# A change to a kernel

A Trainium2 kernel in raw Bass. Each change is traced through the code before it is run; then its result is given, and at the end why.

## The inputs

From the reference program:

~~~python
D_MODEL = 1024
BATCH = 1
SEQ = 512
DEPTH = 1
DSA_PATTERNS = ((128, 1), (512, 4), (2048, 16))
DSA_GROUPS = 3
DSA_HEADS = 8
DSA_HEAD_DIM = 64
DSA_WIDTH = DSA_HEADS * DSA_HEAD_DIM
DSA_BLOCK = 128
ROPE_THETA = 10000.0
GDN_HEADS = 8
GDN_KEY_DIM = 64
GDN_VAL_DIM = 64
GDN_K_WIDTH = GDN_HEADS * GDN_KEY_DIM
GDN_V_WIDTH = GDN_HEADS * GDN_VAL_DIM
GDN_CONV = 4
GDN_CHUNK = 64
NORM_EPS = 1e-6
IN_SIZES = (
    DSA_GROUPS * 3 * DSA_WIDTH,
    DSA_WIDTH,
    2 * GDN_K_WIDTH + GDN_V_WIDTH,
    GDN_V_WIDTH,
    GDN_HEADS,
    GDN_HEADS,
    D_MODEL,
    D_MODEL,
)
IN_WIDTH = sum(IN_SIZES)
GRID_W = 64
CTX_LEN = 256
HEAD_DIM = D_MODEL // 16
A_HEADS = 4
B_HEADS = 4
C_HEADS = 8
A_WIDTH = A_HEADS * HEAD_DIM
B_WIDTH = B_HEADS * HEAD_DIM
C_WIDTH = C_HEADS * HEAD_DIM
MIX_WIDTH = A_WIDTH + B_WIDTH + C_WIDTH
HGRN_CHUNK = 16
HGRN_F_FLOOR = 1e-20
RWKV_W_RANK = 64
RWKV_A_RANK = 64
RWKV_G_RANK = 128
RWKV_LN_EPS = 64e-5
NA_WIN_ROWS = 8
NA_WIN_COLS = 16
def setup_inputs(seed=0):
    out = dict(first_inputs(seed))
    for name, value in second_inputs(seed + 1).items():
        if name != "x":
            out[name + "_2"] = value
    return out
def setup_inputs(seed=0):
    import zlib
    import numpy as np
    out = dict(_drawn_inputs(seed))
    spreads = {}
    factors = {'gdn_norm_w': 3.034,
     'ctx_2': 13.748,
     'norm1_gain_2': 8.0,
     'norm2_gain_2': 37.808,
     'b_ada_2': 2.973,
     'hgrn_gn_gain_2': 64.0,
     'rwkv_w_up_2': 30.384,
     'rwkv_a0_2': 8.0,
     'rwkv_kk_scale_2': 200.0,
     'rwkv_k_a_2': 8.0,
     'rwkv_ln_gain_2': 200.0,
     'rwkv_ln_bias_2': 200.0,
     'na_q_gain_2': 64.0,
     'na_k_gain_2': 64.0,
     'na_rpb_2': 200.0,
     'b_router_group_2': 64.0,
     'b_router_expert_2': 64.0,
     'c_ctx_2': 6.438,
     'rwkv_w0_2': 8.0}
    for name, (base, spread) in spreads.items():
        noise = np.random.default_rng([zlib.crc32(name.encode()), seed]).standard_normal(out[name].shape)
        drawn = base * np.exp(spread * noise) if base else spread * noise
        out[name] = jnp.asarray(drawn.astype(out[name].dtype))
    for name, factor in factors.items():
        out[name] = (out[name] * factor).astype(out[name].dtype)
    return out
~~~

## The kernel

This version passes the check below. Parts that the changes do not touch are left out, as marked.

~~~python
import math
from contextlib import ExitStack
import numpy as np
import concourse.bass as bass
from concourse import mybir
F32 = mybir.dt.float32
ALU = mybir.AluOpType
ACT = mybir.ActivationFunctionType
AX = mybir.AxisListType
P = 128
S = 512
CTX = 256
# ... lines 13 to 34 left out
        self.eng, self.sem, self.n = eng, sem, 0
# ... lines 36 to 54 left out
        s.sem = dict(zip(names, self.handles))
# ... lines 56 to 110 left out
        self.before = [max((b for b in range(g) if self.slot[b] == self.slot[g]), default=None) for g in range(len(tiles))]
# ... lines 112 to 137 left out
class Pairs:
    SEMS = ["halved", "folded", "prod", "copied", "added"]
    def __init__(self, nc, K, at, source, folds, banks, plain=0, ready=None):
        self.nc, self.K, self.at, self.source, self.folds, self.banks, self.plain, self.ready = nc, K, at, source, folds, banks, plain, ready
# ... lines 142 to 145 left out
    def copies(self, q):
        return 2 * min(q, self.plain) + 4 * self.before(q)
    @staticmethod
    def halve(eng, ns, sem, x, y, done=0):
# ... lines 150 to 161 left out
    def fold(self, eng, ns, sem, q):
        if q < self.plain:
            return
        ws, g = self.K.stream, self.at(q)
# ... lines 166 to 189 left out
    def multiply(self, eng, sem, q, halved=(0, 0, 0, 0)):
        nc, ws, g = self.nc, self.K.stream, self.at(q)
# ... lines 192 to 195 left out
        if q < self.plain:
            for i in range(2):
                eng.wait_ge(*ws.arrived(g + i))
                if q >= 2 - i:
                    eng.wait_ge(sem["copied"], self.copies(q - 1 + i))
# ... lines 201 to 208 left out
        folded, prod, copied, added = 4 * self.before(q), 5 * self.before(q), self.copies(q), 3 * self.before(q)
# ... lines 210 to 218 left out
        if q >= 2:
            eng.wait_ge(sem["copied"], self.copies(q - 1))
# ... lines 221 to 225 left out
        if 0 < q <= self.plain:
            eng.wait_ge(sem["copied"], copied)
        elif q:
            eng.wait_ge(sem["added"], added)
# ... lines 230 to 233 left out
        eng.wait_ge(sem["copied"], copied + 1)
# ... lines 235 to 240 left out
        eng.wait_ge(sem["copied"], copied + 3)
# ... lines 242 to 247 left out
        eng.wait_ge(sem["added"], added + 2)
        product("X", own(1, 1), diffs(3), False).then_inc(used, 1)
    def part(self, eng, sem, q, i):
        at, prod = self.at(q), 5 * self.before(q)
        eng.wait_ge(*((sem["prod"], prod + 1), (sem["prod"], prod + 2), (sem["prod"], prod + 3), (self.K.stream.used, at + 2))[i])
        return self.bank(q, "XYXX"[i])[:, :CTX], (0, 1, 0, 1)[i], slice(0, CTX) if i in (0, 3) else slice(CTX, S)
    def more(self, eng, sem, q, i):
        at, prod, copied = self.at(q), 5 * self.before(q), self.copies(q)
        eng.wait_ge(*((self.K.stream.used, at + 1), (sem["prod"], prod + 4), (sem["prod"], prod + 5))[i])
        eng.wait_ge(sem["copied"], copied + i + 1)
        return self.bank(q, "ZXY"[i])[:, :CTX], (0, 1, 0)[i], slice(0, CTX) if i == 0 else slice(CTX, S)
    def copy(self, eng, sem, q, i, raw, shape=None, unit=1):
        if q < self.plain:
            if i % 2 == 0:
                eng.wait_ge(self.K.stream.used, self.at(q) + i // 2 + 1)
                self.nc.scalar.activation(raw(i // 2), self.bank(q, "XY"[i // 2]), ACT.Copy).then_inc(sem["copied"], 1)
# ... lines 264 to 266 left out
        self.nc.scalar.activation(to, ps, ACT.Copy).then_inc(sem["copied"], 1)
    def add(self, eng, sem, q, i, raw, shape=None, unit=1):
# ... lines 269 to 272 left out
        self.nc.vector.tensor_tensor(to, ps, to, ALU.add).then_inc(sem["added"], 1)
    def context_bank(self, q, i):
        return self.bank(q, "Z")[:, :CTX] if q < self.plain and i else self.bank(q + 1, "X")[:, i * CTX:(i + 1) * CTX]
    def context(self, eng, sem, q, i, x):
        ws, g = self.K.stream, self.at(q) + i
# ... lines 278 to 281 left out
    def whole(self, eng, sem, q, i):
        if q < self.plain:
            eng.wait_ge(sem["copied"], self.copies(q) + i + 1)
        else:
            eng.wait_ge(sem["added"], 3 * self.before(q) + 3 - i)
            if i == 1:
                eng.wait_ge(sem["copied"], self.copies(q) + 4)
# ... lines 289 to 293 left out
        after = next(g, None)
# ... lines 295 to 322 left out
def projection(nc, K, h, tiles, banks, emptied=None, free=None, by_vector=False):
    n, first, ws = len(tiles), K.stream.take(len(tiles)), K.stream
    def place(t, out):
        bank, at, width = out[0], out[1], out[2]
# ... lines 327 to 390 left out
def first_norm(nc, K, x, h, cos, sin, scratch, pieces, consts, late, sums):
    n = len(pieces)
    rate, acc, square = scratch[:, 0], scratch[:, 1], scratch[:, 2:4]
    def sync(eng, sem):
        yield 0.0
        stream = K.stream
        eng.dma_start(K.vecs[:], consts["vecs"]).then_inc(sem["vecs"], 16)
        for i, (to, of) in enumerate(pieces):
            eng.dma_start(to, of).then_inc(sem[f"x{i}"], 16)
            if i == 0:
                stream.request(eng, 0)
# ... lines 402 to 404 left out
        for g in range(1, stream.N + 1):
            stream.request(eng, g)
# ... lines 407 to 410 left out
    def scalar(eng, sem):
        yield 0.0
        eng.preload_act_table_set(LOG_EXP)
        for k in range(KD):
            if k % (KD // n) == 0:
                eng.wait_ge(sem[f"x{k * n // KD}"], 16)
            if k >= 3:
                eng.wait_ge(sem["added"], k - 2)
# ... lines 419 to 424 left out
    def tensor(eng, sem):
        yield 1.5 / 24 * 168 / 281
        eng.wait_ge(sem["const"], 16)
        eng.wait_ge(sem["added"], KD - 1)
        nc.tensor.matmul(K.psum[:, sums], K.ones, acc, start=True, stop=True).then_inc(sem["summed"], 1)
    def vector(eng, sem):
        yield 0.0
        eng.wait_ge(sem["vecs"], 16)
        for k in range(KD):
            eng.wait_ge(sem["squared"], k + 1)
            nc.vector.tensor_scalar(x[:, k], x[:, k], K.vec_norm[:, k:k + 1], None, ALU.mult).then_inc(K.weighted, 1)
            if k >= 1:
                if k >= 2:
                    eng.wait_ge(sem["added"], k - 1)
                nc.vector.tensor_tensor(acc, acc, square[:, k % 2], ALU.add).then_inc(sem["added"], 1)
# ... lines 440 to 447 left out
    return Program(["vecs", "const", "tables", "late", "squared", "added", "summed", "rooted"] + [f"x{i}" for i in range(n)],
# ... lines 449 to 454 left out
def context_norm(nc, K, a, ctx, square, out, gain, shift, bank):
# ... lines 456 to 469 left out
    def tensor(eng, sem):
        for k in range(KD):
            yield 0.32 + 0.03 * k
            eng.wait_ge(sem["squared"], k + 1)
            nc.tensor.matmul(K.psum[:, bank, :CTX], K.ones, square[:, k % 2], start=(k == 0), stop=(k == KD - 1)).then_inc(sem["used"], 1)
# ... lines 475 to 514 left out
def token_rows(nc, K, x, h_tok, pre, gain, gain_row, count1, weights):
    NB, HALF = 4, KD // 2
    bank = lambda g: (0, 2, 3, 5)[g % NB]
# ... lines 518 to 528 left out
    def tensor(eng, sem):
        yield 0.0
        for g in range(len(groups) + 2):
            if g >= NB:
                eng.wait_ge(sem["copied"], g - NB + 1)
            for k in range(HALF):
                to = K.psum[:, bank(g), k * P:(k + 1) * P]
                if g < len(groups):
                    t, h = groups[g]
                    m = nc.tensor.transpose(to, x[:, h * HALF + k, t * P:(t + 1) * P], K.ident)
                else:
                    at = (g - len(groups)) * HALF + k
                    m = nc.tensor.matmul(to, gain[:, at:at + 1].broadcast_to([P, P]), K.ident, start=True, stop=True)
            m.then_inc(sem["turned"], 1)
    def scalar(eng, sem):
        yield 0.0
        for g in range(len(groups) + 2):
# ... lines 546 to 551 left out
            m.then_inc(sem["copied"], 1)
    return Program(["turned", "copied"], sync=sync, gpsimd=gpsimd, tensor=tensor, scalar=scalar)
def roped(nc, K, h, out, cos, sin, diffs, folds, raws, banks):
    n, quarter, ws = 12, HD // 2, K.stream
    first = ws.take(2 * n)
    two = Pairs(nc, K, lambda q: first + 2 * q, lambda q: (h, diffs), folds, banks, plain=1, ready=K.weighted)
# ... lines 558 to 621 left out
def values(nc, K, h, v, z, banks, diffs, folds):
    ws, parts, groups = K.stream, KD // 2, 3
    n, nz = parts * groups, 4
    first = ws.take(n + nz)
    two = Pairs(nc, K, lambda q: first + n + 2 * q, lambda q: (h, diffs), folds, banks)
# ... lines 627 to 707 left out
def attention(nc, K, items, ready, s_sb, pt_sb, stat, take, sbanks, tbanks, mbank):
# ... lines 709 to 722 left out
    def tensor(eng, sem):
# ... lines 724 to 731 left out
        def turn(p, side):
            for c, (par, j0, n, who) in enumerate(chunks_of[p], first[p]):
# ... lines 734 to 739 left out
                for j in range(n):
                    m = nc.tensor.transpose(K.psum[:, tbanks[c % 2], j * P:(j + 1) * P],
                                            s_sb[:, p % 2, par, (j0 + j) * P:(j0 + j + 1) * P], K.ident[:])
                m.then_inc(sem["turned"], 1)
        def mix(p):
# ... lines 745 to 755 left out
            for par in range(2):
                m = nc.tensor.matmul(K.psum[par * HD:(par + 1) * HD, mbank, P:2 * P], inv[:, p % 2, par:par + 1].broadcast_to([P, HD]),
                                     K.ident[:], start=True, stop=True)
# ... lines 759 to 843 left out
def dilated_attention(nc, K, sb, qk, v, window, causal, far, stat, gated):
# ... lines 845 to 852 left out
    with Stage(nc, "dsa", "scored", "masked", "lowered", "exped", "turned", "copied_act", "copied_dve", "mixed", "taken") as st:
        sem = st.sem
        def copied(eng, u):
            eng.wait_ge(sem[("copied_act", "copied_dve")[u % 2]], u // 2 + 1)
        @st.block.tensor
        def _(pe):
# ... lines 859 to 871 left out
            def turn(u):
                pe.wait_ge(sem["exped"], 2 * u + 2)
                if u >= 2:
                    copied(pe, u - 2)
                for par in range(2):
                    for j in range(keys(u)):
                        at = (2 * par + j) * P
                        ins = nc.tensor.transpose(K.psum[:, 4 + u % 2, at:at + P], s_sb[:, u % 3, par, j * P:(j + 1) * P], K.ident[:])
                ins.then_inc(sem["turned"], 1)
            def mix(u):
                m, which, t = units[u]
                copied(pe, u)
# ... lines 884 to 950 left out
def dilated_join(nc, K, z, order, far, stat, far_stat, gated, banks):
    low, den = stat[:, 0], stat[:, 1]
    cols = lambda x: x.rearrange("p t h -> p (t h)")
    def tensor(eng, sem):
# ... lines 955 to 961 left out
        for m in range(4):
# ... lines 963 to 967 left out
            for which in range(2):
                for t in range(TT):
                    for par in range(2):
                        weight = stat[:, 0, which, t, 2 * m + par:2 * m + par + 1]
                        ins = nc.tensor.matmul(K.psum[par * HD:(par + 1) * HD, banks[2 * (m % 2) + which], t * P:(t + 1) * P],
                                               weight.broadcast_to([P, HD]), K.ident, start=True, stop=True)
# ... lines 974 to 986 left out
        near, both = cols(low[:, 0]), cols(low[:, 1])
# ... lines 988 to 1011 left out
def first_block(nc, K, a, x1):
# ... lines 1013 to 1016 left out
    K.stream.extra = sb("wring4", [P, KD * P])[:]
    K.gdn_gain = sb("gdn_gain", [P, S])
# ... lines 1019 to 1050 left out
    K.vecs2, K.rows2, K.reset = sb("vecs2", [P, N_VECS2]), sb("rows2", [P, 768]), sb("reset", [P, T2])
# ... lines 1052 to 1056 left out
    K.cond, K.b_ada, K.norm1, K.norm2 = take(16), take(48), take(8), take(8)
    K.hlb, K.mu, K.rw, K.na_gain, K.desc, K.eps_ln = take(8), take(9), take(18), take(2), take(8), take(1)
    K.count, K.one_row = take(SLOTS), take(N_EXP)
    K.mod, K.gains = sb("mod", [P, 48, 2]), sb("gains", [P, 3, KD])
def second_inputs(nc, K):
    K.far, K.inputs = ExitStack(), ExitStack()
    K.nqkv = [K.far.enter_context(nc.sbuf_tensor(n, shape, F32, side="right"))
              for n, shape in (("n_q", [P, 4, S]), ("n_k", [P, 4, T2]), ("n_v", [P, NCH, 512]))]
    K.h2 = K.inputs.enter_context(nc.sbuf_tensor("h2", [P, KD, T2], F32, side="right"))
ADA_GROUPS, ADA_PARTS, ADA_SLOTS = 3, 4, 4
def merge_first(nc, K, h, gated, merged, gates, other, banks):
    n, ws = 2 * KD, K.stream
# ... lines 1069 to 1102 left out
def merge_stage(nc, K, a, h, x1, spare, gatedB, merged):
# ... lines 1104 to 1109 left out
    after = {}
    for part in range(n_parts):
        after.setdefault(2 * KD * part // n_parts + 1, []).append(part)
    n, ws = 2 * KD, K.stream
    first = ws.take(n)
    sources = [(x, quarters(sb(name, [P, 4, nk // 2, CTX]))) for x, name, nk in ((h, "m_diffs", KD), (gatedB, "m_diffsB", 4))]
    two = Pairs(nc, K, lambda q: first + 2 * q, lambda q: sources[q % 2], sb("m_folds", [P, 4, KD // 2 * P]), range(4), plain=1)
    raw = lambda q: lambda i: spare[:, 2 * (q % 2) + i]
    banks = 4
    with Stage(nc, "merge", "gated", "taken", "v", *two.SEMS, *[f"ada{j}" for j in range(ADA_SLOTS)],
               "vecs", "zero", "silud", "used", "adapted", "turned", "modded") as st:
        sem = st.sem
# ... lines 1122 to 1142 left out
        def _(pe):
# ... lines 1144 to 1156 left out
            def turn(g):
# ... lines 1158 to 1160 left out
                for q in range(4):
                    m = nc.tensor.transpose(K.psum[:, banks + 1, q * P:(q + 1) * P], out[:, g % 2, q * P:(q + 1) * P], K.ident[:])
# ... lines 1163 to 1231 left out
def out_project(nc, K, src, x, gain, banks, sums, buffers, diffs, folds):
    n, ws = KD // 2, K.stream
    first, acc, square = ws.take(KD), buffers[:, 0:2], buffers[:, 2:4]
    two = Pairs(nc, K, lambda q: first + 2 * q, lambda q: (src, diffs), folds, banks, plain=1)
# ... lines 1236 to 1240 left out
    def tensor(eng, sem):
# ... lines 1242 to 1245 left out
        for i in range(2):
            nc.tensor.matmul(K.psum[:, sums[i]], K.ones, acc[:, i], start=True, stop=False)
        for i in range(2):
            eng.wait_ge(sem["squared"], 2 * (KD - 1) + i + 1)
            nc.tensor.matmul(K.psum[:, sums[i]], K.ones, square[:, i], start=False, stop=True)
    def vector(eng, sem):
# ... lines 1252 to 1257 left out
        def part(q, i):
            ps, tile, cols = two.part(eng, sem, q, i)
            to = x[:, 2 * q + tile, cols]
            nc.vector.tensor_tensor(to, ps, to, ALU.add).then_inc(sem["copied"], 1)
        def more(q, i):
            ps, tile, cols = two.more(eng, sem, q, i)
            to = x[:, 2 * q + tile, cols]
            nc.vector.tensor_tensor(to, ps, to, ALU.add).then_inc(sem["added"], 1)
# ... lines 1266 to 1269 left out
        for i in range(2):
            yield (0.5 * i + 0.55) / n
            eng.wait_ge(ws.used, first + i + 1)
            nc.vector.tensor_tensor(x[:, i], two.bank(0, "XY"[i]), x[:, i], ALU.add).then_inc(sem["copied"], 1)
# ... lines 1274 to 1304 left out
def early_project(nc, K, a, ring, mix_h, mix_n, x, gain, tiles, banks):
# ... lines 1306 to 1314 left out
    def tensor(eng, sem):
# ... lines 1316 to 1327 left out
        stream(nc, K, banks[n % 2], 4)
# ... lines 1329 to 1349 left out
def last_project(nc, K, a, wide, mix_r, x, gain, mixed, weights, pre, loads):
    acc, raw, n_lg = K.rstd[:, 1], K.rstd[:, 0], N_LOGITS + 1
    side = lambda x: slice(x * HD, x * HD + n_lg)
    bank = lambda t: (0, 2, 5, 6)[t % 4]
# ... lines 1354 to 1360 left out
    def tensor(eng, sem):
# ... lines 1362 to 1379 left out
        eng.wait_ge(sem["added"], KD - 2)
        nc.tensor.matmul(K.psum[side(0), LOGITS], pre.last, acc, start=False, stop=True)
# ... lines 1382 to 1389 left out
    def gpsimd(eng, sem):
# ... lines 1391 to 1398 left out
        nc.gpsimd.tensor_tensor(pre.pairs, K.ident[:, 0:n_lg], K.ident[:, HD:HD + n_lg], ALU.add).then_inc(sem["paired"], 1)
# ... lines 1400 to 1402 left out
    def vector(eng, sem):
        def add(t):
            eng.wait_ge(sem["squared"], t + 1)
            if t >= 2:
                eng.wait_ge(sem["added"], t - 1)
            nc.vector.tensor_tensor(acc, acc, K.tmp[:, t % 2], ALU.add).then_inc(sem["added"], 1)
# ... lines 1409 to 1414 left out
                nc.vector.tensor_tensor(pre.base, K.psum[:, 1, :N_LOGITS], pre.br, ALU.add)
            if t >= 2:
                add(t - 1)
        eng.wait_ge(sem["paired"], 2)
        eng.wait_ge(sem["logits"], 1)
        nc.vector.tensor_copy(raw[side(1)], K.psum[side(1), LOGITS]).then_inc(sem["lifted_too"], 1)
    def scalar(eng, sem):
        yield 1.0
        for t in range(KD):
            eng.wait_ge(sem["taken"], t + 1)
            if t >= 3:
                eng.wait_ge(sem["added"], t - 2)
            nc.scalar.activation(acc if t == 0 else K.tmp[:, t % 2], x[:, t], ACT.Square).then_inc(sem["squared"], 1)
        eng.wait_ge(sem["paired"], 2)
        eng.wait_ge(sem["logits"], 1)
        nc.scalar.activation(raw[side(0)], K.psum[side(0), LOGITS], ACT.Copy).then_inc(sem["lifted"], 1)
        eng.wait_ge(sem["back"], 1)
        nc.scalar.activation(pre.rate, K.psum[:, BACK, 0:TT * n_lg].rearrange("p (t n) -> p t n", n=n_lg)[:, :, N_LOGITS], ACT.Ln,
                             scale=1.0 / D, bias=K.eps).then_inc(sem["rooted"], 1)
        eng.wait_ge(sem["rooted"], 1)
        nc.scalar.activation(pre.rate, pre.rate, ACT.Exp, scale=-0.5)
    return Program(["loaded", "small", "zeroed", "gained", "shifted", "done", "taken", "squared", "added", "logits", "lifted", "lifted_too", "paired", "back", "rooted"],
                   sync=sync, gpsimd=gpsimd, tensor=tensor, vector=vector, scalar=scalar)
def over_heads(ap, n=HD):
    shape = list(ap.shape) + [n]
    return ap.unsqueeze(len(ap.shape)).broadcast_to(shape)
def over_rows(ap, n):
    return ap.unsqueeze(1).broadcast_to([ap.shape[0], n] + list(ap.shape[1:]))
def beats(nc, K, bank, n):
    for i in range(n):
# ... lines 1445 to 1451 stand in the diff
SEED, FIRST_LEVEL, PRELUDE = 8, 3, 0.4
def invert(nc, K, at, xt, n_batch, early, work, lanes, banks, seeds, seed_banks, apart):
    btw, xw, yw = work
    late = HD - early
    eh, lh = slice(early, early + HD), slice(late, late + HD)
    halves = (slice(0, HD), slice(HD, P))
    upper = early > 0
    top = LEVELS - 1
    levels = range(FIRST_LEVEL, LEVELS)
    groups = n_batch // lanes
    steps = [(lanes * g + lane, lv, lane) for g in range(groups) for lv in levels for lane in range(lanes)]
    assert groups == 2
    lots = 2 if apart else 1
    n_it = 4 * n_batch // lots
    rows = range(SEED - 2, -1, -1) if upper else range(1, SEED)
    per_bank = S // (n_it * SEED)
    by_pool = lanes if apart else 2
    eye, own = K.levelc[:, 7, 0:SEED], K.levelc[:, 6]
    def masked(s):
        return sum(lv < top for b, lv, lane in steps[:s + 1])
    def row(g, i):
        bank = K.psum[:, seed_banks[2 * g + i // per_bank]]
        return bank[:, i % per_bank * n_it * SEED:(i % per_bank + 1) * n_it * SEED].rearrange("p (n c) -> p n c", c=SEED)
    def of_group(x, g):
        return x[:, g * n_it:(g + 1) * n_it]
    total, pre = len(steps), PRELUDE
    def when(x):
        return pre + (1 - pre) * min(1.0, x / total)
    def gpsimd(eng, sem):
        yield 0.0
        nc.gpsimd.tensor_copy(seeds.x[:], over_rows(eye, lots * n_it)).then_inc(sem["eyed"], 1)
        for lane in range(lanes - by_pool, lanes):
            ins = nc.gpsimd.tensor_tensor(yw[:, lane], at[:, lanes + lane, :, 0], over_rows(own, 4), ALU.mult)
        ins.then_inc(sem["cut"], 1)
        for s, (b, lv, lane) in enumerate(steps):
# ... lines 1487 to 1494 left out
            nc.gpsimd.tensor_tensor(btw[:, lane], at[:, b, :, 0], over_rows(mask, 4), ALU.mult).then_inc(sem["between"], 1)
    def tensor(eng, sem):
# ... lines 1497 to 1506 left out
                for h in halves:
                    if lv < top - 1 or h == eh:
                        m = nc.tensor.matmul(bank[h, 0, i], xw[h, lane, 1, i], yw[h, lane, i], start=True, stop=True)
                if lv < top - 1:
                    continue
                for h in halves:
                    m = nc.tensor.matmul(bank[h, 1, i], yw[h, lane, i], xw[h, lane, 1, i], start=True, stop=True)
            m.then_inc(sem["xy"], 1)
        def lay(g):
            eng.wait_ge(sem["cut0"], 1)
            if g == 1 or not apart:
                eng.wait_ge(sem["cut"], 1)
            for n, (x, lane, i) in enumerate((x, lane, i) for x in ((btw, yw)[g:g + 1] if apart else (btw, yw)) for lane in range(lanes) for i in range(4)):
                for h in halves:
                    m = nc.tensor.matmul(row(g, SEED - 1)[h, n], x[h, lane, i], eye[h], start=True, stop=True)
            m.then_inc(sem["laid"], 1)
        def spread(g):
            eng.wait_ge(sem["packed"], g + 1)
            for i, r in enumerate(rows):
                m = nc.tensor.matmul(row(g, i), seeds.rep[:, r], of_group(seeds.own, g), start=True, stop=True)
            m.then_inc(sem["spread"], 1)
        yield 0.2 * pre
        if apart:
            stream(nc, K, banks[0], 3)
        lay(0)
        if apart:
            stream(nc, K, banks[0], 1)
        yield 0.3 * pre
        spread(0)
        if apart:
# ... lines 1537 to 1543 stand in the diff
                eng.wait_ge(sem["between"], masked(s))
            if lv == FIRST_LEVEL:
                eng.wait_ge(sem["begun"], b + 1)
            if s >= lanes:
                eng.wait_ge(sem["updated"], s - lanes + 1)
            if s >= 2:
                eng.wait_ge(sem["ycopied"], s - 1)
            bank = K.psum[:, banks[s % 2], :4 * HD].rearrange("p (i n) -> p i n", i=4)
            for i in range(4):
                if lv == top:
                    m = nc.tensor.matmul(bank[lh, i], at[eh, b, i, 1], xw[eh, lane, 0, i], start=True, stop=True)
                    continue
                for h in halves:
                    m = nc.tensor.matmul(bank[h, i], btw[h, lane, i], xw[h, lane, 0, i], start=True, stop=True)
            m.then_inc(sem["y"], 1)
            yield when(s + 0.5)
            if s >= 1:
                products(s - 1)
        products(total - 1)
        if apart:
            stream(nc, K, banks[(total - 1) % 2], 2)
    def scalar(eng, sem):
        yield 0.0
        nc.scalar.activation(xt[lh, :, :, eh], own[lh].unsqueeze(1).unsqueeze(1).broadcast_to([HD, n_batch, 4, HD]), ACT.Copy, scale=0.0)
        for s, (b, lv, lane) in enumerate(steps):
            yield when(s + 0.5)
            eng.wait_ge(sem["y"], s + 1)
            if s == 0:
                eng.wait_ge(sem["laid"], lots)
            if s >= lanes:
# ... lines 1574 to 1576 left out
    def vector(eng, sem):
# ... lines 1578 to 1581 left out
        def pack(g):
            eng.wait_ge(sem["laid"], g + 1)
            nc.vector.tensor_tensor(of_group(seeds.own, g), row(g, SEED - 1), over_rows(eye, n_it), ALU.subtract).then_inc(sem["packed"], 1)
# ... lines 1585 to 1593 left out
        def begin(s):
# ... lines 1595 to 1600 left out
            link(nc.vector.tensor_tensor(wide(xw[:, lane, 1]), seed, wide(over_rows(own, 4)), ALU.mult))
# ... lines 1602 to 1641 left out
def invert_stage(nc, K, name, at, xt, n_batch, early, work, seeds, lanes=4):
# ... lines 1643 to 1645 left out
def head_norm(nc, K, x, nt, nh, gain, square, stat, bias=None, eps=None, ready=None):
# ... lines 1647 to 1673 left out
def head_norm_stage(nc, K, name, x, nt, nh, gain, square, stat, bias=None, eps=None):
    weave(nc, name, head_norm(nc, K, x, nt, nh, gain, square, stat, bias, eps))
def rms(nc, K, tiles, n, gains, mean, banks, after=2.5, early=1.0):
# ... lines 1677 to 1739 left out
def gdn_logs(nc, K, ba, g, beta, g_scr):
    x, y = g_scr[:, 0].rearrange("p (t h) -> p t h", h=8), g_scr[:, 1].rearrange("p (t h) -> p t h", h=8)
    def vector(eng, sem):
        link = Chain(eng, sem["v"])
        yield 0.0
        link(nc.vector.tensor_tensor(x, ba[:, :, 8:16], over_rows(K.dt_bias, TT), ALU.add))
        nc.vector.tensor_tensor(y, ba[:, :, 8:16], over_rows(K.dt_bias, TT), ALU.add).then_inc(sem["x0"], 1)
# ... lines 1747 to 1754 left out
        link(nc.vector.tensor_tensor(g[:], x, over_rows(K.a_log, TT), ALU.mult))
# ... lines 1756 to 1769 left out
def gdn_rows(nc, K, g, beta, g_scr, Gt, wide, qkv, q_e, kb_e, row_e, banks):
# ... lines 1771 to 1775 left out
    def tensor(eng, sem):
# ... lines 1777 to 1780 left out
        nc.tensor.matmul(K.psum[:, banks[0], 32:64], K.ones, gf, start=True, stop=True).then_inc(sem["sums"], 1)
        for i in range(8):
# ... lines 1783 to 1786 left out
            for c in range(TT):
                at = 8 * c + 2 * m
                ins = nc.tensor.matmul(K.psum[:, bank_of(i), c * P:(c + 1) * P], wide[:, which, at:at + 2].rearrange("p a b -> p (a b)"),
                                       (K.upto, K.ident)[which], start=True, stop=True)
# ... lines 1791 to 1811 left out
def gdn_products(nc, K, g, Gt, qkv, kb_e, at, attn, dec, dec2, banks):
# ... lines 1813 to 1863 left out
    def gpsimd(eng, sem):
        for b in range(n):
# ... lines 1866 to 1869 left out
            nc.gpsimd.tensor_tensor(dec2[:, b % 2, 0], dec[:, b % 2], over_rows(K.before, 4), ALU.mult)
            nc.gpsimd.tensor_tensor(dec2[:, b % 2, 1], dec[:, b % 2], over_rows(K.upto, 4), ALU.mult).then_inc(sem["masked"], 1)
# ... lines 1872 to 1878 left out
def gdn_scan(nc, K, xt, attn, q_e, kb_e, row_e, k_decay, v_beta, state, zz, vn, upd, o, banks):
# ... lines 1880 to 1907 left out
    def vector(eng, sem):
        link = Chain(eng, sem["v"])
        for c in range(TT - 1):
# ... lines 1911 to 1913 left out
            if c == 0:
                ins = nc.vector.tensor_tensor(state[:], updated, over_rows(K.head_ones, 4), ALU.mult)
            else:
                link(nc.vector.tensor_tensor(upd[:], updated, over_rows(K.head_ones, 4), ALU.mult))
# ... lines 1918 to 1975 left out
        (20, head_norm(nc, K, o, TT, 8, K.gdn_gain[:], square, g_scr[:, 1], ready=(K.z_gated, 1))),
        (5, turns(nc, K, [o[:, c, m * P:(m + 1) * P] for m in range(4) for c in range(TT)],
                  lambda m, ps: nc.vector.tensor_tensor(gatedB[:, m], ps, gatedB[:, m], ALU.mult), near)))
    zs = [Tile([(0, 0, S, part_of(0, S), True, gatedB[:, t].unsqueeze(1), S)]) for t in range(4)]
    weave(nc, "gx", chain, follow(
        (30, projection(nc, K, h, zs, (4, 4, 5, 5), emptied=K.z_emptied, by_vector=True)),
        (82, merge_first(nc, K, h, gatedA, merged, K.rstd, gatedB, ((6, 7), (4, 5))))), table=LOG_EXP)
    ph.close()
BA = 32
def conv(nc, K, h, diffs, folds, x_c, qkv, banks, w_ba, ba, stack, loads):
    n, ws, by_group = 6, K.stream, K.tmp[:, 0]
    first = ws.take(2 * n)
    two = Pairs(nc, K, lambda q: first + 2 * q, lambda q: (h, diffs), folds, banks)
    raw = lambda q: lambda i: x_c[:, 2 * (q % 2) + i, 3:]
    def gpsimd(eng, sem):
        for q in range(n):
            yield q / n
            for _ in two.fold(eng, nc.gpsimd, sem, q):
                pass
    def tensor(eng, sem):
        for q in range(n):
            for at in two.multiply(eng, sem, q):
                yield (q + at) / n
        eng.wait_ge(sem["loaded"], 16 * len(loads))
        eng.wait_ge(sem["copied"], two.copies(n - 1))
        for k in range(KD):
            m = nc.tensor.matmul(two.bank(n, "X")[k % 4 * BA:(k % 4 + 1) * BA], w_ba[:, k], h[:, k, 0:S], start=(k < 4), stop=(k >= 4))
        m.then_inc(sem["ba_groups"], 1)
        eng.wait_ge(sem["ba_lifted"], 1)
        eng.wait_ge(sem["stacked"], 1)
# ... lines 2006 to 2011 stand in the diff
            nc.scalar.activation(qkv[:, t], qkv[:, t], ACT.Silu)
        for q in range(n):
            for i in range(4):
                yield (q + (0.2, 0.35, 0.5, 1.05)[i]) / n
                if q >= 2 and i < 2:
                    eng.wait_ge(sem["convd"], 2 * (q - 2) + i + 1)
                two.copy(eng, sem, q, i, raw(q))
                if q and i in (0, 2):
                    silu(2 * (q - 1) + i // 2)
        eng.wait_ge(sem["ba_groups"], 1)
        nc.scalar.activation(by_group, two.bank(n, "X"), ACT.Copy).then_inc(sem["ba_lifted"], 1)
        silu(2 * (n - 1))
        eng.wait_ge(sem["ba"], 1)
        nc.scalar.activation(ba[:].rearrange("p t n -> p (t n)"), two.bank(n, "X")[:, 0:64], ACT.Copy)
        silu(2 * (n - 1) + 1)
    def vector(eng, sem):
        link = Chain(eng, sem["v"])
        yield 0.0
        link(nc.vector.memset(x_c[:, :, 0:3], 0.0))
        nc.vector.tensor_reduce(stack, K.ident.rearrange("p (g c) -> p c g", c=BA)[:, 0:16], AX.X, ALU.add).then_inc(sem["stacked"], 1)
        for q in range(n):
            for i in range(3):
                yield (q + (0.65, 0.8, 0.92)[i]) / n
                two.add(eng, sem, q, i, raw(q))
            for i in range(2):
                t, x = 2 * q + i, x_c[:, 2 * (q % 2) + i]
                yield (q + (0.95, 1.15)[i]) / n
                two.whole(eng, sem, q, i)
                link(nc.vector.tensor_scalar(qkv[:, t], x[:, 0:S], K.conv[:, t, 0:1], None, ALU.mult))
                for j in range(1, 4):
# ... lines 2042 to 2059 left out
class Projected:
    def __init__(self):
        self.contexts = (0, 1, 5, 6)
    def ready(self, eng, q):
        eng.wait_ge(self.sem["copied"], self.two.copies(q + 1))
        if self.two.before(q + 1):
            eng.wait_ge(self.sem["added"], 3 * self.two.before(q + 1))
# ... lines 2067 to 2069 left out
def hgrn_projections(nc, K, h2, f, q_, nq, nk, diffs, folds, banks):
    n, ws = 7, K.stream
    first = ws.take(2 * n)
    latents, contexts = h2[:, :, CTX:], h2[:, :, 0:CTX]
    two = K.hx.two = Pairs(nc, K, lambda q: first + 2 * q, lambda q: (latents, diffs), folds, banks, plain=1, ready=K.h2_ready)
# ... lines 2075 to 2098 left out
    def tensor(eng, sem):
        K.hx.sem = sem
# ... lines 2101 to 2108 left out
        for q in range(n):
            for j, x in enumerate(two.multiply(eng, sem, q, (1, 2, 3, 4) if q == 1 else (0, 0, 0, 0))):
# ... lines 2111 to 2113 left out
                if q and q in K.hx.contexts and j == 1:
                    eng.wait_ge(sem["copied"], two.copies(q))
# ... lines 2116 to 2120 left out
        K.hx.sem = sem
# ... lines 2122 to 2136 left out
        K.hx.sem = sem
# ... lines 2138 to 2228 left out
def turns(nc, K, jobs, emit, banks, taken=None):
    groups = [jobs[i:i + 4] for i in range(0, len(jobs), 4)]
    n, nb = len(groups), len(banks)
    def tensor(eng, sem):
        left = sem["taken"] if taken is None else taken
        for g, group in enumerate(groups):
# ... lines 2235 to 2237 left out
            for j, x in enumerate(group):
                m = nc.tensor.transpose(K.psum[:, banks[g % nb], j * P:(j + 1) * P], x, K.ident)
# ... lines 2240 to 2247 left out
def hgrn_levels(nc, K, q, k, c, acc, e, f, banks):
# ... lines 2249 to 2261 left out
    def vector(eng, sem):
        def pick(i):
            mask = (K.ident if i == 0 else K.level[:, i - 1]).bitcast(mybir.dt.uint32)
            for m in range(2):
# ... lines 2266 to 2269 left out
                for par in range(2):
                    ins = nc.vector.copy_predicated(acc[:, par, m], over_rows(mask, TT),
# ... lines 2272 to 2328 left out
def hgrn_states(nc, K, k_outT, ig, q_in, acc, e_tot, kv, states, o, banks):
    def tensor(eng, sem):
# ... lines 2331 to 2340 left out
        for t in range(TT):
# ... lines 2342 to 2344 left out
            if t >= 2:
                eng.wait_ge(sem["copied"], t - 1)
# ... lines 2347 to 2356 left out
    def vector(eng, sem):
        link = Chain(eng, sem["v"])
        for j in range(NCH):
            yield 0.4 * (j + 0.7) / NCH
            eng.wait_ge(sem["kv"], j + 1)
            nc.vector.tensor_tensor(kv[:, j], K.psum[:, banks[j % 2]].rearrange("p (n x) -> p n x", n=4), over_rows(K.head_ones, 4), ALU.mult).then_inc(sem["masked"], 1)
# ... lines 2363 to 2375 left out
    def scalar(eng, sem):
        for t in range(TT):
            yield 0.77 + 0.07 * t
            eng.wait_ge(sem["out"], t + 1)
            nc.scalar.activation(o[:, t], K.psum[:, banks[2 + t % 2], 0:256], ACT.Copy).then_inc(sem["copied"], 1)
    return Program(["kv", "masked", "state", "v", "out", "copied"], tensor=tensor, vector=vector, scalar=scalar)
# ... lines 2382 to 2447 left out
def neighbourhood_tables(nc, K, loads, table, window, none):
# ... lines 2449 to 2452 left out
    def vector(eng, sem):
        yield 0.0
        nc.vector.memset(none[:], 0.0)
        for w in range(3):
            for hh in range(0, 8, 4):
# ... lines 2458 to 2461 left out
                nc.vector.scalar_tensor_tensor(tb, tb, HD ** 0.5, over_rows(window[:, w], 32), ALU.mult, ALU.add)
# ... lines 2463 to 2491 left out
def rwkv_projections(nc, K, h2, p_mix, px, diffs, folds, banks):
    n, ws = 4, K.stream
# ... lines 2494 to 2498 left out
    two = Pairs(nc, K, lambda q: first + 2 * q, lambda q: (latents, diffs), folds, banks)
# ... lines 2500 to 2516 left out
    def tensor(eng, sem):
# ... lines 2518 to 2525 left out
        for q in range(n):
            for j, at in enumerate(two.multiply(eng, sem, q, (1, 2, 3, 4) if q == 0 else (0, 0, 0, 0))):
# ... lines 2528 to 2532 left out
                if q and q in with_context and j == 1:
                    eng.wait_ge(sem["copied"], two.copies(q))
# ... lines 2535 to 2539 left out
        for j in range(2):
            yield starts[n] + (1 - starts[n]) * j / 2
            eng.wait_ge(*((sem["copied"], two.copies(n - 1)), (sem["added"], 3 * n - 2))[j])
# ... lines 2543 to 2612 left out
def rwkv_gates(nc, K, p_mix, up_w, g_T, bank):
    def tensor(eng, sem):
        for t in range(TT):
            yield t / TT
            if t >= 1:
                eng.wait_ge(sem["copied"], t)
            nc.tensor.matmul(K.psum[:, bank, 0:256], p_mix[:, 8, CTX + t * P:CTX + (t + 1) * P], up_w[:, 2], start=True, stop=True).then_inc(sem["done"], 1)
    def scalar(eng, sem):
        for t in range(TT):
            yield (t + 0.5) / TT
            eng.wait_ge(sem["done"], t + 1)
            nc.scalar.activation(g_T[:, t], K.psum[:, bank, 0:256], ACT.Copy).then_inc(sem["copied"], 1)
    return Program(["done", "copied"], tensor=tensor, scalar=scalar)
# ... lines 2626 to 2632 left out
        (8, rwkv_gates(nc, K, p_mix, up_w, g_T, bank)), over=50)
# ... lines 2634 to 2644 left out
def rwkv_end(nc, K, moves, states, re, y, mean, sq, extra, g, mix):
# ... lines 2646 to 2652 left out
    def tensor(eng, sem):
        def carry(n):
            nc.tensor.matmul(out(n), K.ident, y[:, outs[n][1]], start=True, stop=False)
# ... lines 2656 to 2666 left out
        def turn(n):
# ... lines 2668 to 2670 left out
            for m in range(2):
                to, side = K.psum[:, mix_bank[n % 2], m * P:(m + 1) * P], slice(m * P, (m + 1) * P)
                nc.tensor.matmul(to, extra[:, lat, side], K.ident, start=True, stop=False)
                if m == 0:
                    eng.wait_ge(sem["scaled"], n + 1)
                ins = nc.tensor.matmul(to, g[:, lat, side], K.ident, start=False, stop=True)
# ... lines 2677 to 2781 left out
        both = sb("c", [P, 2, 2, T2], p2)
# ... lines 2783 to 2854 left out
def rwkv_decays(nc, K, kk, r_, kd, ak, lw, ci, ce, at, kke, koT, re, e_tot, banks, scores):
# ... lines 2856 to 2875 left out
    def scalar(eng, sem):
# ... lines 2877 to 2887 left out
        for j in range(0, NCH, 2):
            yield (0.75 + 0.04 * j) * share
            eng.wait_ge(sem["turned"], j + 1)
            nc.scalar.activation(koT[:, j], K.psum[:, banks[j]], ACT.Copy).then_inc(sem["copied"], 1)
# ... lines 2892 to 2894 left out
    def tensor(eng, sem):
        yield 0.6 * share
        eng.wait_ge(sem["scaled"], 2)
        for j in range(NCH):
            for w in range(2):
                for m in range(2):
                    ins = nc.tensor.transpose(K.psum[:, banks[j], (2 * w + m) * P:(2 * w + m + 1) * P], ko[:, w, m, j * P:(j + 1) * P], K.ident[:])
            ins.then_inc(sem["turned"], 1)
        eng.wait_ge(sem["copied"], NCH // 2)
# ... lines 2904 to 2910 left out
    return Program(["diffed", "exped", "scaled", "turned", "copied"] + scores.sems, tensor=tensor, scalar=scalar, vector=vector, gpsimd=gpsimd)
def rwkv_products(nc, K, d, kke, koT, bt, cd, xt, v_T, re, e_tot, y, kz, wu, moves, end):
# ... lines 2913 to 2915 left out
    with Stage(nc, f"rw{d}", "keyed", "kcopied", "solved", "scopied", "moved", "mtaken", "read", "rtaken", "begun", "btaken", "scaled", "weighed", "v") as st:
        sem = st.sem
        @st.block.tensor
        def _(pe):
            def keys(j):
# ... lines 2921 to 2923 left out
                for m in range(2):
                    nc.tensor.transpose(bank[:, m * P:(m + 1) * P], kke[:, m, j * P:(j + 1) * P], K.ident[:])
# ... lines 2926 to 3011 left out
        def _(dve):
# ... lines 3013 to 3017 left out
            for j in range(NCH):
# ... lines 3019 to 3026 left out
                if end and j == 2:
                    link(nc.vector.tensor_tensor(extra, extra, over_rows(bias, TT), ALU.add))
                    link(nc.vector.tensor_tensor(extra, extra, g[:], ALU.mult))
                if end and j == 3:
                    nc.vector.tensor_tensor(g[:], g[:], over_rows(gain, TT), ALU.mult)
                if j != last:
                    dve.wait_ge(sem["moved"], moved_before(j) + 1)
                    bank = K.psum[:, 4 + j % 2].rearrange("p (w n) -> p w n", w=4)
                    if j == first:
                        nc.vector.tensor_tensor(moves[:, j, 2:4], bank[:, 2:4], over_rows(K.head_ones, 2), ALU.mult).then_inc(sem["mtaken"], 1)
                    else:
                        link(nc.vector.tensor_tensor(moves[:, j], bank, over_rows(K.head_ones, 4), ALU.mult))
                        for m in range(2):
                            ins = nc.vector.scalar_tensor_tensor(moves[:, j, m], K.ident, e_tot[:, m, j:j + 1], moves[:, j, m], ALU.mult, ALU.add)
# ... lines 3041 to 3054 left out
        sem = st.sem
# ... lines 3056 to 3093 left out
def rwkv_scores(nc, K, d, r_, kk, kd, ak, both, bias, at, bt, cd, spare, small, banks):
# ... lines 3095 to 3144 left out
    def vector(eng, sem):
        def take(u):
            j, kt = units[u]
            eng.wait_ge(sem["scored"], u + 1)
            for qt in range(kinds(j)):
                mask = (K.before, K.upto)[qt] if d == 0 else (K.after, K.from_)[qt]
                if kt == 0 and qt == 0:
                    for rows in (eh, lh):
                        wide = over_rows(over_rows(mask[rows, rows], 2), 2)
# ... lines 3154 to 3157 left out
                ins = nc.vector.tensor_tensor(pairs(to), score(u, qt, whole, whole), over_rows(over_rows(mask[:], 2), 2), ALU.mult)
# ... lines 3159 to 3212 left out
def router(nc, K, pre, lg, both, rank, weights, cnt, scr, bank, totals):
# ... lines 3214 to 3220 left out
    def tensor(eng, sem):
# ... lines 3222 to 3224 left out
        eng.wait_ge(sem["both"], 1)
        nc.tensor.matmul(K.psum[:, bank, 0:N_EXP * TT], K.upto, both.rearrange("p e t -> p (e t)"), start=True, stop=False)
        for u in range(TT - 1):
            m = nc.tensor.matmul(ranks[:, :, u + 1:], K.ones, over_heads(both[:, :, u], TT - 1 - u), start=False, stop=(u == TT - 2))
        m.then_inc(sem["ranked"], 1)
        for u in range(TT):
            m = nc.tensor.matmul(K.psum[:, totals, 0:N_EXP], K.ones, both[:, :, u], start=(u == 0), stop=(u == TT - 1))
        m.then_inc(sem["ranked"], 1)
        stream(nc, K, 6, 1)
    def vector(eng, sem):
        link = Chain(eng, sem["v"])
        yield 0.0
        def first_of(x, top, to, n):
            link(nc.vector.tensor_tensor(to, x, over_heads(top, n), ALU.is_equal))
            link(nc.vector.tensor_tensor(to, to, over_rows(K.desc[:, 8 - n:8], TT), ALU.mult))
# ... lines 3240 to 3258 left out
        chosen(nc, both, f12, fg).then_inc(sem["both"], 1)
# ... lines 3260 to 3266 left out
        eng.wait_ge(sem["both"], 1)
# ... lines 3268 to 3285 left out
def place(nc, K, link, ready, bank, scr, pos, weights, kept, share, lots, lots_i, n_lots, pscr):
# ... lines 3287 to 3322 left out
    link(nc.vector.tensor_tensor(m, over_rows(base, N_EXTRA), over_heads(x, N_EXP), ALU.is_le))
    link(nc.vector.tensor_tensor(t32, base, more, ALU.add))
    link(nc.vector.tensor_tensor(m2, over_rows(t32, N_EXTRA), over_heads(x, N_EXP), ALU.is_gt))
    link(nc.vector.tensor_tensor(m, m, m2, ALU.mult))
    yield
    link(nc.vector.tensor_tensor(m2, m, over_rows(base, N_EXTRA), ALU.mult))
    link(nc.vector.tensor_reduce(lots[:, 1], m2, AX.X, ALU.add))
    link(nc.vector.tensor_tensor(m2, m, over_rows(K.count[:, 0:N_EXP], N_EXTRA), ALU.mult))
# ... lines 3331 to 3351 left out
        lg, both = sb("m_lg", [P, TT, N_LOGITS], p2), sb("m_both", [P, N_EXP, TT], p2)
# ... lines 3353 to 3403 left out
def lot_select(nc, K, W, s, rank_e, slots):
    return nc.vector.tensor_tensor(W.sel[:, :, s], over_heads(rank_e, SLOTS), over_rows(slots, TT), ALU.is_equal)
def lot_gather(nc, K, W, h_tok, both, ks=range(KD)):
# ... lines 3407 to 3419 left out
def lot_up(nc, K, W, s, weights, first=0):
# ... lines 3421 to 3428 left out
def lots_turn(nc, K, W):
    for f in range(FT):
        m = nc.tensor.transpose(K.psum[:, TURN, f * P:(f + 1) * P], W.hid[:, f * P:(f + 1) * P], K.ident[:])
# ... lines 3432 to 3440 left out
def experts_stage(nc, K, a, h_tok, rank, result, W, weights, slots, place_rest, pos, kept, share, lots, lots_i, n_lots, gain_row, out, pre):
# ... lines 3442 to 3446 left out
    with Stage(nc, "moe", "selected", "half", "gathered", "xcopied", "gated", "made", "turned", "tcopied", "rcopied", "stored", "placed",
               "ready", "shared", "sturned", "scopied", "weighed", "summed", "joined", "piled", "added", "out",
               "m_loaded", "m_selected", "m_gathered", "m_xcopied", "m_upped", "m_gated", "m_hidden", "m_shared", "m_turned", "m_tcopied",
               "m_downed", "m_rcopied", "m_piled", "m_over", "m_v", *[f"soft{i}" for i in range(2 * TT)]) as st:
        sem = st.sem
# ... lines 3452 to 3459 left out
        def _(sync):
# ... lines 3461 to 3463 left out
            def body(x):
# ... lines 3465 to 3470 left out
                sync.wait_ge(sem["added"], x * KD + 2 * KD)
                sync.sem_inc(sem["m_over"], 1)
            further(sync, body)
            for t in range(TT):
                sync.wait_ge(sem["added"], ends.index((t, 1)) + 1)
# ... lines 3476 to 3487 left out
        def _(pe):
# ... lines 3489 to 3520 left out
            def turn_shares(n):
                for t in range(TT):
                    m = nc.tensor.transpose(K.psum[:n, GATHER, t * P:(t + 1) * P], W.sel[:, t].rearrange("p s n -> p (s n)")[:, :n], K.ident)
# ... lines 3524 to 3527 left out
            stream(nc, K, DOWN, 2)
# ... lines 3529 to 3544 left out
            def body(x):
                pe.wait_ge(sem["m_selected"], x + 1)
                pe.wait_ge(sem["added"], x * KD + KD)
# ... lines 3548 to 3607 left out
        def _(dve):
# ... lines 3609 to 3620 left out
            def add(j, bank):
                t, h = ends[j]
                to = fetched[0][:, t, h * 512:(h + 1) * 512]
                return nc.vector.tensor_tensor(to, to, K.psum[:, bank], ALU.add).then_inc(sem["added"], 1)
# ... lines 3625 to 3658 left out
            def body(x):
# ... lines 3660 to 3673 left out
                dve.wait_ge(sem["added"], x * KD + KD)
# ... lines 3675 to 3728 left out
def build(nc, a, out):
    Stage.turn = 0
    K = Kept()
# ... lines 3732 to 3734 left out
    K.psum = top.enter_context(nc.psum_tensor("psum", [P, 8, 512], F32))
    K.const = const = sb("const", [P, 8, P])
    K.ident, K.ones, K.head_ones, K.rot, K.upto, K.before, K.from_, K.after = (const[:, i] for i in range(8))
    K.level = sb("level", [P, LEVELS, P])
    K.halves = K.level[:].rearrange("p l n -> p (l n)")[:, :8 * HD].rearrange("p (l n) -> p l n", n=HD)
    K.levelc = K.halves
    K.tmp, K.rstd, K.stat = sb("tmp", [P, 2, S]), sb("rstd", [P, 2, S]), sb("stat", [P, 8])
    K.vecs = vecs = sb("vecs", [P, 2 * KD + 48 + 16 + 1])
    K.vec_norm, K.vec_fnorm = vecs[:, 0:KD], vecs[:, KD:2 * KD]
    K.conv = vecs[:, 2 * KD:2 * KD + 48].rearrange("p (t j) -> p t j", j=4)
    K.dt_bias, K.a_log = vecs[:, 2 * KD + 48:2 * KD + 56], vecs[:, 2 * KD + 56:2 * KD + 64]
    K.eps = vecs[:, 2 * KD + 64:2 * KD + 65]
    x1 = sb("x1", [P, KD, S])
    second_buffers(nc, K)
    K.ring_stack = ExitStack()
    K.exp_landed, K.exp_used = [nc.alloc_semaphore(f"expert{i}") for i in range(ExpertWeights.N)], nc.alloc_semaphore("expert_used")
# ... lines 3751 to 3756 left out
    K.stream = Stream(nc, ring, w1[:24] + values + w1[24:28] + w1[28:40] + w1[40:44] + merges[0] + merges[1] + outs
                      + w2[2:6] + w2[0:2] + w2[15:23] + w2[23:27] + w2[27:31] + w2[8:14] + w2[6:8] + w2[14:15],
                      24 + len(values) + 4 + 12 + 4 + len(merges[0]) + len(merges[1]) + len(outs))
    K.h_emptied, K.z_emptied, K.z_gated, K.mixed, K.x_again, K.weighted, K.tables, K.normed, K.h2_ready = (
        nc.alloc_semaphore(n) for n in ("h_emptied", "z_emptied", "z_gated", "mixed", "x_again", "weighted", "tables", "normed", "h2_ready"))
    K.hx = Projected()
# ... lines 3763 to 3775 left out
def constants():
# ... lines 3777 to 3780 left out
    const = np.stack([i == j, np.ones((P, P)), i // HD == j // HD, rot, i <= j, i < j, i >= j, i > j], 1)
# ... lines 3782 to 3801 left out
def second_arrays(c, ctx, c_ctx, norm1_gain, norm2_gain, w_ada, b_ada, w_in, w_out, hgrn_lb_logits, hgrn_gn_gain,
# ... lines 3803 to 3819 left out
    out["vecs2"] = np.concatenate([cond, columns(b_ada[0]), columns(norm1_gain[0]), columns(norm2_gain[0]), hlb,
                                   columns(rwkv_mu[0]), *rw, *na, desc, np.full((P, 1), 64e-5, f32),
                                   rows(np.arange(SLOTS).astype(f32)), np.ones((P, N_EXP), f32)], 1)
# ... lines 3823 to 3874 left out
~~~

## The check

Each version is built for the chip and then run in the instruction-level simulator with its race detector on. The run must end, and the outputs must be finite and agree with the reference within bounds. A version can fail by a data race, a semaphore race, a deadlock, NaN or inf, wrong values, a read of memory that it has not written, or a refusal by the build. The simulator fills memory that was never written with NaN and refuses most reads of bytes that still belong to an earlier tile. The race detector takes semaphore waits and drains, with what follows from them, as order. Queue order serves between TensorE's matmuls and transposes, except in the row-tile case below; on another engine it does not order a compute instruction's write after an earlier compute instruction's read, whatever the distance. It also counts as data races, when nothing orders them, two engines on one PSUM bank and 32-partition quadrant, reads included; two matmuls from different row tiles of one tiling mode into one bank and quadrant; and two Pool instructions in which different Q7 cores both read or both write the same 16 partitions, the cores being counted from each operand's start partition. A wait on an engine's compute instruction covers its earlier compute instructions. Most reads of SBUF or PSUM bytes last written under another tensor's name are refused, padding included.

## Change 1, to the kernel above

~~~diff
--- before.py
+++ after.py
@@ -1445,7 +1445,7 @@
         nc.tensor.matmul(K.psum[:, bank, 0:P], K.ident, K.ones, start=True, stop=True)
 def stream(nc, K, bank, n):
     for i in range(n):
-        nc.tensor.matmul(K.psum[:, bank].rearrange("p (i n) -> p i n", i=4), K.ident, over_rows(K.ones, 4), start=True, stop=True)
+        nc.tensor.matmul(K.psum[:, bank, 256:512].rearrange("p (i n) -> p i n", i=2), K.ident, over_rows(K.ones, 2), start=True, stop=True)
 class Seeds:
     def __init__(self, rep, own, x, t):
         self.rep, self.own, self.x, self.t = rep, own, x, t
@@ -1537,7 +1537,7 @@
             lay(1)
             stream(nc, K, banks[0], 1)
             spread(1)
-            stream(nc, K, banks[0], 3)
+            stream(nc, K, banks[0], 1)
         for s, (b, lv, lane) in enumerate(steps):
             yield when(s)
             if lv < top:
@@ -2006,6 +2006,7 @@
         for t in range(TT):
             m = nc.tensor.matmul(two.bank(n, "X")[:, 16 * t:16 * t + 16], by_group[:, t * P:(t + 1) * P], stack, start=True, stop=True)
         m.then_inc(sem["ba"], 1)
+        stream(nc, K, two.banks[n % 2], 3)
     def scalar(eng, sem):
         def silu(t):
             eng.wait_ge(sem["convd"], t + 1)
~~~

### Trace

1. Hunks in order.
 - `stream`: the output shrinks from all 512 columns of `bank` to columns 256:512, and the moving operand from `over_rows(K.ones, 4)` to `over_rows(K.ones, 2)`. Every caller is affected.
 - `invert`, `tensor`: the last `stream(nc, K, banks[0], ...)` before the steps goes from 3 matmuls to 1.
 - `conv`, `tensor`: after `m.then_inc(sem["ba"], 1)` there are three new stream matmuls into `two.banks[n % 2]`. No semaphore is added.

2. Shapes in `stream`. Columns 256:512 with i=2 give [P, 2, 128]. `K.ones` is const[:, 1], [P, 128], and `over_rows(…, 2)` gives [P, 2, 128]. The output is 256 fp32 at byte 1024 of the bank, inside one 2 KiB bank. `K.ident` is a 128 x 128 stationary operand. These operands are legal.

3. Does the narrower `start=True` write disturb sums in the lower half? By the Trainium skill's PSUM page, a starting matmul clears written-bits over the whole bank in the quadrants it writes, but not the data. So the clear is as wide as before, and columns 0:256 now keep their data. In `invert` the printed step matmuls into `banks[s % 2]` cover `:4 * HD` = 256 columns, each with `start=True, stop=True`, so none adds onto an earlier partial sum. Closed for those lines.

4. `invert` with two fewer matmuls. `stream` increments nothing, so no wait loses an increment. The first step s=0 writes columns 0:256 of banks[0] with starting matmuls. The next stream at `banks[(total - 1) % 2]` hits the same bank as before, with a smaller footprint inside it. A bank conflict is counted per bank and quadrant, so shrinking adds none. Other callers, `early_project`, `router` with bank 6 and `stream(nc, K, DOWN, 2)`, keep their bank and position. Closed.

5. `conv`: which bank is `two.banks[n % 2]`? n = 6, so it is `two.banks[0]`. The body of `Pairs.bank` is left out. The printed waits show the pattern: for plain pairs, i=0 (X) waits from q >= 2 for `copies(q - 1)`, the copies of pair q-2 and earlier, while i=1 (Y) waits from q >= 1 for `copies(q)`, those of pair q-1. So X alternates over two banks and Y is reused at each pair. `context_bank` likewise uses `bank(q + 1, "X")` as a bank apart from pair q's. The natural reading is X at banks[q % 2], so `bank(6, "X")` is banks[0], the very bank of the `ba` results.

6. Who reads that bank then? On scalar: `eng.wait_ge(sem["ba"], 1)`, then `nc.scalar.activation(ba[:]..., two.bank(n, "X")[:, 0:64], ACT.Copy)`. On tensor: the TT matmuls write columns 16t to 16t+15 of `two.bank(n, "X")`, the last carrying `ba` += 1, and next come three stream matmuls. Trace: `ba` reaches 1 at t=3's completion; ACT may start its read of columns 0:64; PE has already been allowed to issue the streams into columns 256:512 of the same bank, all four quadrants.

7. Does anything order them? `ba` covers the matmuls up to the increment, not the streams after it. The ACT read has no increment in the printed line, and PE waits for nothing between `then_inc(sem["ba"], 1)` and `stream`. The preceding waits `ba_lifted` and `stacked` precede the `ba` matmuls; `ba_lifted` comes from ACT's earlier read of the same bank. ACT's wait orders only the earlier matmuls before the read.

8. Do disjoint columns save it? No: the PSUM page says a TensorE write and a ScalarE read in one bank and quadrant collide even at disjoint columns, and the check counts this as a race. Values in columns 0:64 would be right, so the narrowing in hunk one looks protective while guarding only addresses.

9. If the hidden mapping put banks[0] elsewhere, what then? It would belong to pair 5's X, Y or Z. For Y, the last DVE add of pair 5 (`more` i=2, bank Y) reads after `prod + 5`, and PE waits only `added + 2` in `multiply`, so that too would be unordered with the streams. For Z or pair 5's X, the `added + 2` wait and ACT's copies before `ba_lifted` would cover the reads. That escape needs a mapping at odds with step 5.

10. Weighing: hunks one and two close. The third puts a TensorE write into the bank that ScalarE is released to read by the immediately preceding increment, with no wait between. The streams neither block a semaphore nor alter a consumed value, so a hang or wrong values is not expected first. The forecast is a PSUM bank race in `conv` between the streams and the `ba` copy; the remaining doubt is the unseen body of `bank`.

Verdict before the run: it fails with a data race (chance of passing: 5 in 100).

### Result

The version failed with a data race.

~~~text
PsumBankConflict: PSUM bank conflict (core 0): Activation READ(psum) and the earlier PE WRITE(psum) both use PSUM bank 0, partitions 0-31, and nothing orders them: the earlier instruction is PE instruction #1116 and engine Activation is only synchronized with PE instructions through #1113.
Prior Instruction I-3083 :  PE Matmult out=[dt.float32@psum_set+256:[[4096, 128], [1, 256]]] in=[dt.float32@const_set+128:[[1024, 128], [0, 2], [1, 128]], dt.float32@const_set:[[1024, 128], [1, 128]]] start_tensor_calc=True stop_tensor_calc=True tile_size=(128, 128) tile_position=(0, 0) 
Current Instruction I-3384 : ACT Activation wait:S[gp_0_ba]>=1 out=[dt.float32@g_ba_set:[[64, 128], [1, 64]]] in=[dt.float32@psum_set:[[4096, 128], [1, 64]], 0, 1, 0] func=ActivationFunctionType.Copy 
~~~

## Trying a fix

Steps 6 to 8 found this fault. PE #1116 is the last of the three new streams, writing bank 0 from column 256; the Activation's `gp_0_ba` wait covers PE only through #1113, the incrementing matmul. The streams must precede that increment but follow the `ba_lifted` wait.

~~~diff
--- before.py
+++ after.py
@@ -2004,8 +2004,8 @@
         eng.wait_ge(sem["ba_lifted"], 1)
         eng.wait_ge(sem["stacked"], 1)
+        stream(nc, K, two.banks[n % 2], 3)
         for t in range(TT):
             m = nc.tensor.matmul(two.bank(n, "X")[:, 16 * t:16 * t + 16], by_group[:, t * P:(t + 1) * P], stack, start=True, stop=True)
         m.then_inc(sem["ba"], 1)
-        stream(nc, K, two.banks[n % 2], 3)
     def scalar(eng, sem):
         def silu(t):
~~~

The `ba` increment now follows the streams in PE order, so the copy's wait covers them. The earlier read into `by_group` is finished by the `ba_lifted` wait. Streams and `ba` matmuls use the same bank, quadrants and full tile, and the latter start their own disjoint columns afresh, so values hold. No count or allocation changes. What remains is a fault elsewhere from the narrowed `stream` that the first stop hid, which the printed callers do not suggest. Chance of passing: 93 in 100.

The patched version passed the check.

The run confirms the order in the simulator; the patched version was not run on a chip. The patch cures the fault and keeps three streams, but they no longer run beside the `ba` copy and now stand ahead of the `ba` matmuls. The cause's "must precede that increment" is too strong: a wait for the copy's end, or a bank whose readers have finished, would also serve. Hunks one and two passed only together with the rest.

## Why change 1 failed

The deciding rule is in the check and on the Trainium skill's PSUM page: two engines on one bank and quadrant conflict even at disjoint columns. Before the change, the `ba` matmuls were the last TensorE instructions of `conv`, so nothing of it followed the increment into the reader's bank. On a chip an overlap raises `PSUM_COLLISION` (status 1004) and the colliding reads mostly return wrong data.

The trace in hindsight. The real cause was reached. Steps 6 to 8 decided it. One remark is too strong: step 8's "Values in columns 0:64 would be right" holds for the bytes stored there, but by the PSUM page a colliding read, even at disjoint columns, mostly returns wrong data on a chip. Step 10's remark that the streams do not "alter a consumed value" is too strong for the same reason. Step 5 rested on the left-out body of `bank`; the waits it cites for X and Y stand under `if q < self.plain`, and `conv` passes no `plain`, so they do not run there. The message settles that guess: write and read are both in bank 0. Step 9's second possibility, an add from Y still unordered, recounts correctly: PE had waited for `added` 15 + 2 = 17, while the third add of pair 5 makes 18. The patched version keeps the streams in `two.banks[0]`, so that possibility does not arise.

To carry over. When filler matmuls are added after the increment that releases a reader, check the bank they write against that reader and every reader still pending: other columns of the same bank and quadrant do not separate TensorE from ScalarE or VectorE.
